# A change to a kernel

A Trainium2 kernel in raw Bass. Each change is traced through the code before it is run; then its result is given, and at the end why.

## The inputs

From the reference program:

~~~python
D_MODEL = 2048
BATCH = 1
SEQ = 256
DEPTH = 1
DEC_BATCH = 1
DEC_SEQ = 64
PAST_LEN = 512
CHUNK = 64
Q_BLOCK = 128
EPS = 1e-6
NEG_INF = -1e30
D_FF = 5632
DA_HEADS = 8
DA_HALF = 64
DA_HEAD_DIM = 2 * DA_HALF
DA_WIDTH = DA_HEADS * DA_HEAD_DIM
MLA_HEADS = 8
Q_LORA = 512
KV_LORA = 256
QK_NOPE = 128
QK_ROPE = 64
QK_HEAD = QK_NOPE + QK_ROPE
V_HEAD = 128
MLA_WIDTH = MLA_HEADS * V_HEAD
MIX_WIDTH = DA_WIDTH + MLA_WIDTH
IN_COLS = 3 * DA_WIDTH + Q_LORA + KV_LORA + QK_ROPE
ROPE_THETA = 10000.0
kernel_name = "hymba_diffattn_mla_macaron_stream"
_drawn_inputs = setup_inputs
def setup_inputs(seed: int = 0) -> dict:
    key = jax.random.key(seed)
    ks = jax.random.split(key, 32)
    f32 = jnp.float32
    L = DEPTH
    def nrm(k, shape, scale=1.0):
        return jax.random.normal(k, shape, f32) * scale
    def gain(k, n):
        return 1.0 + 0.05 * nrm(k, (L, n))
    return {
        "x_prompt": nrm(ks[0], (BATCH, SEQ, D_MODEL)),
        "x_sample": nrm(ks[1], (DEC_BATCH, DEC_SEQ, D_MODEL)),
        "cache_da_k": nrm(ks[2], (L, DEC_BATCH, PAST_LEN, DA_HEADS, DA_HEAD_DIM)),
        "cache_da_v": nrm(ks[3], (L, DEC_BATCH, PAST_LEN, DA_HEADS, DA_HEAD_DIM)),
        "cache_mla_ckv": nrm(ks[4], (L, DEC_BATCH, PAST_LEN, KV_LORA)),
        "cache_mla_krope": nrm(ks[5], (L, DEC_BATCH, PAST_LEN, QK_ROPE)),
        "ffn1_norm": gain(ks[6], D_MODEL),
        "ffn1_w_gate": nrm(ks[7], (L, D_MODEL, D_FF), D_MODEL ** -0.5),
        "ffn1_w_up": nrm(ks[8], (L, D_MODEL, D_FF), D_MODEL ** -0.5),
        "ffn1_w_down": nrm(ks[9], (L, D_FF, D_MODEL), D_FF ** -0.5),
        "mix_norm": gain(ks[10], D_MODEL),
        "w_in": nrm(ks[11], (L, D_MODEL, IN_COLS), D_MODEL ** -0.5),
        "da_lambda_q1": nrm(ks[12], (L, DA_HALF), 0.1),
        "da_lambda_k1": nrm(ks[13], (L, DA_HALF), 0.1),
        "da_lambda_q2": nrm(ks[14], (L, DA_HALF), 0.1),
        "da_lambda_k2": nrm(ks[15], (L, DA_HALF), 0.1),
        "da_subln": gain(ks[16], DA_HEAD_DIM),
        "mla_q_norm": gain(ks[17], Q_LORA),
        "mla_w_uq": nrm(ks[18], (L, Q_LORA, MLA_HEADS * QK_HEAD), Q_LORA ** -0.5),
        "mla_kv_norm": gain(ks[19], KV_LORA),
        "mla_w_ukv": nrm(ks[20], (L, KV_LORA, MLA_HEADS * (QK_NOPE + V_HEAD)), KV_LORA ** -0.5),
        "w_out": nrm(ks[21], (L, MIX_WIDTH, D_MODEL), MIX_WIDTH ** -0.5),
        "ffn2_norm": gain(ks[22], D_MODEL),
        "ffn2_w_gate": nrm(ks[23], (L, D_MODEL, D_FF), D_MODEL ** -0.5),
        "ffn2_w_up": nrm(ks[24], (L, D_MODEL, D_FF), D_MODEL ** -0.5),
        "ffn2_w_down": nrm(ks[25], (L, D_FF, D_MODEL), D_FF ** -0.5),
        "final_norm": 1.0 + 0.05 * nrm(ks[26], (D_MODEL,)),
    }
def setup_inputs(seed=0):
    import zlib
    import numpy as np
    out = dict(_drawn_inputs(seed))
    spreads = {}
    factors = {'cache_mla_krope': 2.711, 'da_lambda_q2': 8.0, 'mla_q_norm': 8.0, 'ffn2_norm': 3.25}
    for name, (base, spread) in spreads.items():
        noise = np.random.default_rng([zlib.crc32(name.encode()), seed]).standard_normal(out[name].shape)
        drawn = base * np.exp(spread * noise) if base else spread * noise
        out[name] = jnp.asarray(drawn.astype(out[name].dtype))
    for name, factor in factors.items():
        out[name] = (out[name] * factor).astype(out[name].dtype)
    return out
~~~

## The kernel

This version passes the check below. Parts that the changes do not touch are left out, as marked.

~~~python
from contextlib import ExitStack
import numpy as np
import concourse.bass as bass
from concourse import mybir
F32 = mybir.dt.float32
F32R = mybir.dt.float32r
ALU = mybir.AluOpType
ACT = mybir.ActivationFunctionType
AX_X = mybir.AxisListType.X
P = 128
D = 2048
KT = D // P
SEQ = 256
DEC = 64
T = SEQ + DEC
PAST = 512
CHUNK = 64
KEYS = PAST + DEC
F = 5632
UC = 512
# ... lines 21 to 26 left out
KVL = 256
ROPE = 64
QKH = DH + ROPE
# ... lines 30 to 36 stand in the diff
BIG = 1e30
SLOPES = [2.0 ** (-8.0 * (i + 1) / HEADS) for i in range(HEADS)]
HB = 4
RAW_SLOTS = 4
SPLIT_SLOTS = 2
TOK = [(0, P), (P, P), (SEQ, DEC)]
NTOK = T + PAST
Y_JOBS = [(j, t, r0, rows) for j in range(4) for t, (r0, rows) in enumerate(TOK)]
C_ID, C_STACK, C_SWAP = 0, 128, 192
C_COS, C_SIN, C_DIST, C_DISTS, C_ALL = 320, 640, 960, 1344, 1920
G_F1, G_MIX, G_F2, G_FIN, G_SUB, G_Q, G_KV, G_ALL = 0, 16, 32, 48, 64, 65, 69, 71
FFN_UNITS, FFN_GROUPS = 12 * PARTS, 6 * PARTS
# ... lines 49 to 57 left out
GR_Z = FFN_GROUPS
GR_OA = GR_Z + 8
# ... lines 60 to 68 left out
Z_TILE = [3, 0, 1, 2]
W_ALL = 15488
X_TOK, S_ROWS, S_LROWS = 0, 11904, 12032
# ... lines 72 to 78 stand in the diff
M_SQ2, M_CCT, M_CCKV, M_CKR, M_RT = 7168, 8704, 9728, 12608, 13120
M_WUKT, M_OLAT = M_P, M_AT + 768
M_CNEW, M_CTNEW = 8192, 8320
# ... lines 82 to 89 left out
def build(nc, x_prompt, x_sample, cache_k, cache_v, cache_ckv, cache_kr,
# ... lines 91 to 93 left out
          y_prompt, y_sample, k_prompt, v_prompt, ckv_prompt, kr_prompt,
          k_sample, v_sample, ckv_sample, kr_sample):
    ctx = ExitStack()
    with ctx:
        def sb(name, shape, dt):
            return ctx.enter_context(nc.sbuf_tensor(name, shape, dt))
        def sem(name):
            return ctx.enter_context(nc.semaphore(name))
# ... lines 102 to 109 left out
        work = sb("work", [P, W_ALL], F32)
# ... lines 111 to 119 left out
        ps = ctx.enter_context(nc.psum_tensor("ps", [P, 8, 512], F32))
        ident = tab[:, C_ID:C_ID + P]
# ... lines 122 to 132 left out
        ck_in = sem("ck_in")
# ... lines 134 to 141 left out
        drained = sem("drained")
# ... lines 143 to 153 left out
        mov_lo_done = sem("mov_lo_done")
# ... lines 155 to 163 left out
        up_tile = sem("up_tile")
        h_tile = sem("h_tile")
        h_hi_done = sem("h_hi_done")
# ... lines 167 to 172 stand in the diff
        biased = sem("biased")
        max_ready = sem("max_ready")
        exp_done = sem("exp_done")
        rows_ready = sem("rows_ready")
        prompt_ready = sem("prompt_ready")
        at_ready = sem("at_ready")
# ... lines 179 to 204 left out
        k_stored = sem("k_stored")
        v_stored = sem("v_stored")
# ... lines 207 to 226 left out
        def wk(at, n, rows=slice(0, P)):
            return work[rows, at:at + n]
        def wk3(at, a, b, rows=slice(0, P)):
            return work[rows, at:at + a * b].rearrange("p (a b) -> p a b", a=a)
        def p_at(h):
            return D_P3 if h % HB == HB - 1 else D_P + DPW * (h % 2)
        def x_part(q, t):
            r0, rows = TOK[t]
            cols = slice(UC * q, UC * q + UC)
            return x_prompt[0, r0:r0 + rows, cols] if t < 2 else x_sample[0, :, cols]
        def x_tokens(q, t):
            return wk(X_TOK + t * D + UC * q, UC, slice(0, TOK[t][1]))
        def x_bank(j):
            return 4 + j % 4
        def y_rows(n):
            j, t, r0, rows = Y_JOBS[n]
            return (y_prompt[0, r0:r0 + rows, UC * j:UC * j + UC] if t < 2
                    else y_sample[0, :, UC * j:UC * j + UC])
        def y_tokens(n):
            j, t, r0, rows = Y_JOBS[n]
            return wk(Y_TOK + t * D + UC * j, UC, slice(0, rows))
# ... lines 248 to 254 left out
        def half_free(g):
            return g - 1
        def scores_half(hf):
# ... lines 258 to 265 stand in the diff
                return n - JOB_CTOK
            hb, j = (n - JOB_KV) // JOB_HB, (n - JOB_KV) % JOB_HB
            return (4, 5, 6, 7, 3)[j] if j < J_K[2] else turned_half(HEADS + 2 * hb) + (0, 1, 2, 0)[j - J_K[2]]
# ... lines 269 to 287 left out
        def score_seg(at, width, b=0):
            if at >= 768:
                return ps[:, b + 2:b + 4, :].rearrange("p a b -> p (a b)")[:, at - 768:at - 768 + width]
# ... lines 291 to 296 stand in the diff
            def load(n, i, src, width=UC):
                if n >= RAW_SLOTS:
                    sp.wait_ge(lo_done, n - RAW_SLOTS + 1 + 12 * i)
                if n - RAW_SLOTS in U_UKV:
                    sp.wait_ge(job_ready, JOB_KV + JOB_HB * U_UKV.index(n - RAW_SLOTS) + J_UKT[1] + 1)
                dst = raw[:, n % RAW_SLOTS, :].rearrange("p (k c) -> p k c", k=UK)[:, :, 0:width]
                sp.dma_start(dst, src).then_inc(raw_in[n % RAW_SLOTS], 16)
            sp.dma_start(tab[:, 0:C_STACK], table[:, 0:C_STACK]).then_inc(id_in, 16)
            def x_load(q):
                for t in range(3):
                    sp.dma_start(x_tokens(q, t), x_part(q, t)).then_inc(x_in[q] if q else x_first[t], 16)
            def ffn_loads(u0, gate, up, down):
                if u0 == 0:
                    x_load(0)
                    for k in range(UK):
                        sp.dma_start(raw[:, 0, UC * k:UC * k + UC], gate[0, P * k:P * k + P, 0:UC]
# ... lines 313 to 321 left out
                if u0 == 0:
                    sp.dma_start(tab[:, C_STACK:C_ALL], table[:, C_STACK:C_ALL]).then_inc(tab_in, 16)
                with sp.Fori(0, PARTS - 1) as i:
# ... lines 325 to 333 left out
            def z_loads(z):
                for q in range(4):
                    n = U_Z + 4 * z + q
                    if z in (3, 6):
                        sp.wait_ge(lo_done, n - RAW_SLOTS + 1)
                        c = Z_COLS[z] + P * Z_TILE[q]
                        sp.dma_start(raw[:, n % RAW_SLOTS, :].rearrange("p (k c) -> p k c", k=KT),
                                     w_in[0, :, c:c + P].rearrange("(k p) c -> p k c", p=P)
# ... lines 342 to 349 stand in the diff
                n = U_UKV[hb]
                sp.wait_ge(lo_done, n - RAW_SLOTS + 1)
                sp.dma_start(raw[:, n % RAW_SLOTS, :].rearrange("p (k c) -> p k c", k=2),
# ... lines 353 to 358 left out
            for j in range(3):
                n = U_UQ + j
                sp.wait_ge(lo_done, n - RAW_SLOTS + 1)
                for k in range(UK):
# ... lines 363 to 366 left out
                    else:
                        dst = dst.rearrange("p (h c) -> p h c", c=DH)
                        src = uq[:, k, HB * (j - 1):HB * j, 0:DH]
                    sp.dma_start(dst, src).then_inc(raw_in[n % RAW_SLOTS], 16)
            for q in range(2):
                out_load(U_OA2 + q, q, 2)
            sp.wait_ge(n_out, 4)
            for k in range(2):
                sp.dma_start(wk3(M_WUV + HEADS * DH * k, HEADS, DH),
# ... lines 376 to 383 left out
            ffn_loads(U_F2, ffn2_gate, ffn2_up, ffn2_down)
            for n in range(Y_FIRST):
# ... lines 386 to 392 stand in the diff
        def _(pool):
            pool.memset(ones[:, :], 1.0).then_inc(ones_set, 1)
            pool.wait_ge(raw_in[0], 16)
            for c, v in enumerate((lq1, lq2, lk1, lk2)):
                pool.dma_start(wk(S_LROWS, HALF, slice(c, c + 1)), v).then_inc(lam_in, 16)
            for col, g, n in ((G_MIX, mix_norm[0], KT), (G_F2, ffn2_norm[0], KT), (G_FIN, final_norm, KT),
                              (G_SUB, da_subln[0], 1), (G_Q, q_norm[0], 4), (G_KV, kv_norm[0], 2)):
                pool.dma_start(wk(S_ROWS, P, slice(col, col + n)),
# ... lines 401 to 408 left out
            def scale_gate(f, i):
                pool.wait_ge(silu_done, PARTS * f + 1 + i)
                pool.tensor_tensor(wk3(F_GS, 4, T), wk3(F_GS, 4, T), R4, ALU.mult).then_inc(gate_scaled, 1)
            def store_tokens(at, width, col, dst_prompt, dst_sample, stored):
                for t, (r0, rows) in enumerate(TOK):
# ... lines 414 to 424 stand in the diff
                    cols = slice(UC * hf, UC * hf + UC)
                    if hf == 0:
# ... lines 427 to 439 stand in the diff
                             cache_ckv[0, 0].rearrange("(k p) c -> p k c", p=P)).then_inc(cc_in, 16)
                kr_src = cache_kr[0, 0].rearrange("(k p) c -> p k c", p=P)
                for half in range(2):
                    pool.dma_start(wk3(M_CKR, 4, P)[:, :, ROPE * half:ROPE * half + ROPE],
# ... lines 444 to 453 left out
        def _(act):
            def hi(n, i=0, cols=None):
# ... lines 456 to 458 left out
                if cols is None:
                    act.copy(w_hi[:, n % SPLIT_SLOTS, :], raw[:, n % RAW_SLOTS, :]).then_inc(hi_done, 1)
                else:
                    for c, (to, at, w) in enumerate(cols):
# ... lines 463 to 483 left out
            def ffn(f, u0, g0):
                def silu(i):
                    act.wait_ge(drained, (g0 + 3 + 6 * (i - 1)) if not isinstance(i, int) else (g0 + 1))
                    act.activation(wk(F_GS, 4 * T), wk(F_GS, 4 * T), ACT.Silu).then_inc(silu_done, 1)
                def split_h(g, i):
                    act.wait_ge(drained, g + 1 + 6 * i)
# ... lines 490 to 540 left out
                for k in range(4):
                    if k < 3:
                        act.wait_ge(h_tile, 3 * (PARTS * (f + 1) - 1) + k + 1)
                    else:
                        act.wait_ge(drained, g0 + FFN_GROUPS - 4)
                    act.copy(h_hi[:, T * k:T * k + T], wk(F_H + T * k, T)).then_inc(h_hi_done, 1)
                def last_steps(q):
                    act.wait_ge(drained, g0 + FFN_GROUPS - 4 + q + 1)
# ... lines 549 to 585 left out
            def out_steps(q):
                act.wait_ge(drained, GR_OB + 4 + q + 1)
# ... lines 588 to 597 left out
            def first_part_hi(n, k):
# ... lines 599 to 602 left out
                cols = slice(UC * k, UC * k + UC)
                act.copy(w_hi[:, n % SPLIT_SLOTS, cols], raw[:, n, cols]).then_inc(first_hi if k < UK - 1 else hi_done, 1)
# ... lines 605 to 631 left out
            def z_steps(z):
                for j in range(4):
# ... lines 634 to 637 left out
                    if z in (3, 6) and j == 2:
                        norm_root(z // 3, D_CKT, D_CV, 4 * T)
# ... lines 640 to 646 left out
            def drain_job(n, dst, src):
                act.wait_ge(job_ready, n + 1)
                act.copy(dst, src).then_inc(job_drained, 1)
            def exps(c, src, p, scale):
                act.wait_ge(max_ready, c + 1)
                st = stat[:, c % 2, :]
                for k, (a, w) in enumerate(SEGS):
# ... lines 654 to 657 left out
                act.wait_ge(n_mean, k)
                act.activation(wk(y, n), wk(v, n), ACT.Sqrt).then_inc(n_root, 1)
            def da_exps(h):
# ... lines 661 to 674 stand in the diff
                        d = slice(HALF * half, HALF * half + HALF)
                        last = act.copy(wk3(D_QD, 4, P, d)[:, :, DEC * half:DEC * half + DEC],
                                        wk3(D_QT, 4, T, d)[:, :, SEQ:T])
                    last.then_inc(qd_set, 1)
                if j == 3:
                    da_exps(HB * hf)
            for hf in range(2):
                for z in range(3 * hf, 3 * hf + 3):
# ... lines 683 to 690 stand in the diff
                    b = 4 * hf
                    act.copy(wk(D_AT, 384), ps[:, b, 0:384])
                    act.copy(wk(D_AT + 384, 512), ps[:, b + 1, :])
                    act.copy(wk(D_AT + 896, P), ps[:, b, 384:512]).then_inc(at_copied, 1)
                h0 = HB * hf
# ... lines 696 to 703 left out
                act.wait_ge(o_copied, h0 + HB)
                act.activation(wk(D_KT, 4 * T), wk(D_QT, 4 * T), ACT.Square).then_inc(n_sq, 1)
# ... lines 706 to 710 left out
            def latent_steps(j):
                if j == 1:
                    o_hi(0, D_O0)
                if j == 2:
                    act.wait_ge(drained, GR_Z + 7)
                    act.activation(wk(M_SQ, 4 * T), wk(M_CQ, 4 * T), ACT.Square).then_inc(n_sq, 1)
                    o_hi(1, D_O1)
                if j == 3:
                    drain_job(JOB_CC, wk(M_KR + T, PAST), ps[:, job_bank(JOB_CC), :])
# ... lines 720 to 723 left out
            act.wait_ge(drained, GR_Z + 8)
# ... lines 725 to 727 left out
            for a in range(2):
                drain_job(JOB_CC + 1 + a, wk(M_CCT + PAST * a, PAST), ps[:, job_bank(JOB_CC + 1 + a), :])
# ... lines 730 to 734 left out
            for t, (r0, rows) in enumerate(TOK):
                n = JOB_CTOK + t
                drain_job(n, wk(ctok_at(t), T, slice(0, rows)), ps[0:rows, job_bank(n), 0:T])
            act.wait_ge(job_drained, JOB_CTOK + 3)
            for t, (r0, rows) in enumerate(TOK):
# ... lines 740 to 742 left out
                act.dma_start(dc, wk(at, KVL, slice(0, rows))).then_inc(ctok_stored, 16)
                act.dma_start(dk, wk(at + KVL, ROPE, slice(0, rows))).then_inc(ctok_stored, 16)
# ... lines 745 to 748 left out
            act.copy(latents(h_hi)[:, :, 0:SEQ], wk3(M_CKV, 2, T)[:, :, 0:SEQ]).then_inc(n_hi, 1)
            act.copy(wk3(M_CNEW, 2, DEC), wk3(M_CKV, 2, T)[:, :, SEQ:T]).then_inc(n_hi, 1)
            next_hi(U_OA2 + 1)
            def mla_exps(c):
                act.wait_ge(at_ready, c)
                exps(c, lambda a, w: score_seg(a, w, pair_half((c - HEADS) // 2)), M_P, MLA_SCALE)
            def mla_copy(c):
                act.wait_ge(at_ready, c + 1)
# ... lines 757 to 768 left out
            for hb in range(2):
                jk, c0 = JOB_KV + JOB_HB * hb, HEADS + 2 * hb
                def drain_k(hh):
                    n = jk + J_K[hh]
                    drain_job(n, wk(M_KN + SEQ * hh, SEQ), ps[:, job_bank(n), 0:SEQ])
                def drain_v(t):
                    n = jk + J_V[t]
                    drain_job(n, wk(M_VM + UC * t, UC), ps[:, job_bank(n), :])
                for a in range(2):
                    drain_job(jk + J_UKT[a], wk(M_WUKT + UC * a, UC), ps[:, job_bank(jk + J_UKT[a]), :])
# ... lines 779 to 784 left out
                drain_job(jk + J_QABS, wk(M_QABS, UC), ps[:, job_bank(jk + J_QABS), :])
# ... lines 786 to 820 left out
        def _(dve):
# ... lines 822 to 840 left out
            def moving_lo(e, q, col):
# ... lines 842 to 845 left out
                last.then_inc(mov_lo_done, 1)
# ... lines 847 to 863 left out
            def ffn(f, u0, g0):
                def drain_gate(s, i, g):
                    dve.wait_ge(unit_used, s + 1 + 12 * i)
                    dve.tensor_tensor(wk3(F_GS, 4, T), bank4(g), R4, ALU.mult).then_inc(drained, 1)
                def drain_up_tile(i, k):
# ... lines 869 to 874 left out
                    dve.tensor_tensor(wk(F_H + T * k, T), bank4(g0 + 1)[:, k, :], wk(F_GS + T * k, T),
                                      ALU.mult).then_inc(h_tile if k < 3 else drained, 1)
# ... lines 877 to 880 left out
                def drain_down(s, i, g, q):
                    dve.wait_ge(unit_used, s + 1 + 12 * i)
                    dve.scalar_tensor_tensor(xT[:, 4 * q:4 * q + 4, :], bank4(g), 0.5, xT[:, 4 * q:4 * q + 4, :],
                                             ALU.mult, ALU.add).then_inc(drained, 1)
# ... lines 885 to 998 left out
            dve.memset(wk(X_TOK + 2 * D, D, slice(DEC, P)), 0.0).then_inc(x_padded, 1)
# ... lines 1000 to 1007 left out
            def first_part_lo(n, k):
                dve.wait_ge(first_hi if k < UK - 1 else hi_done, 3 * n + k + 1 if k < UK - 1 else n + 1)
                cols = slice(UC * k, UC * k + UC)
                dve.tensor_tensor(w_lo[:, n % SPLIT_SLOTS, cols], raw[:, n, cols],
                                  w_hi[:, n % SPLIT_SLOTS, cols].bitcast(F32), ALU.subtract).then_inc(first_lo if k < UK - 1 else lo_done, 1)
            def x_norm():
# ... lines 1014 to 1023 left out
                for t, (r0, rows) in enumerate(TOK):
                    last = dve.tensor_scalar(wk(F_ACC + P * t, P, slice(0, rows)), ones[0:rows, :],
# ... lines 1026 to 1044 left out
            def z_drain(z, dst, tiles=4):
                dve.wait_ge(unit_used, U_Z + 4 * z + 4)
                to, src, r = wk3(dst, tiles, T), bank4(GR_Z + z)[:, 0:tiles, :], over(rstd[:, :], tiles)
                if z in (0, 3):
                    dve.scalar_tensor_tensor(to, src, DA_SCALE, r, ALU.mult, ALU.mult).then_inc(drained, 1)
                else:
                    dve.tensor_tensor(to, src, r, ALU.mult).then_inc(drained, 1)
            def z_steps(z, before=None):
                for j in range(4):
# ... lines 1054 to 1057 left out
                    if z == 0 and j == 2:
                        norm_mean(1, 4 * ((GR_Z + 1) % 2))
# ... lines 1060 to 1062 left out
                        da_norm(z // 3 - 1, j)
                    if z in (4, 7):
                        da_norm(z // 3 - 1, 4 + j)
# ... lines 1066 to 1075 stand in the diff
                link(dve.reciprocal(st[:, 15:20], st[:, 10:15]))
                return st
            def maxes(c, prompt, sample, scale):
# ... lines 1079 to 1082 left out
                dve.tensor_scalar(st[:, 5:10], st[:, 0:5], -scale, None, ALU.mult).then_inc(max_ready, 1)
            def bias_and_max(h):
                if h == 0:
# ... lines 1086 to 1092 stand in the diff
                    dve.memset(wk(p + PW, P - DEC), 0.0)
                dve.scalar_tensor_tensor(wk3(p, 2, PH), over(tab[:, C_DIST:C_DIST + PH], 2), -SLOPES[h],
                                         ps[:, b:b + 2, 0:PH], ALU.mult, ALU.add)
                dve.scalar_tensor_tensor(wk(p + 768, PAST), tab[:, C_DISTS:C_DISTS + PAST], -SLOPES[h],
                                         ps[:, b + 2, :], ALU.mult, ALU.add)
                dve.scalar_tensor_tensor(wk(p + 768 + PAST, DEC), tab[:, C_DISTS + PAST:C_DISTS + KEYS], -SLOPES[h],
                                         ps[:, b, PH:PH + DEC], ALU.mult, ALU.add).then_inc(biased, 1)
                dve.wait_ge(biased, h + 1)
                st = stat[:, h % 2, :]
                pairs = wk3(p, 2, PH)
# ... lines 1103 to 1105 left out
            def da_norm(hf, j):
                if j == 1:
                    dve.wait_ge(n_sum, hf + 1)
                    dve.tensor_scalar(wk3(D_CKT, 4, T), ps[:, 4 * hf:4 * hf + 4, 0:T], 1.0 / DH, EPS, ALU.mult,
# ... lines 1110 to 1114 left out
                if j == 4:
                    newton(D_CKT, D_CV, D_KT, 4 * T)
                if j == 5:
                    y, a = wk(D_CV, 4 * T), wk(D_KT, 4 * T)
                    link(dve.scalar_tensor_tensor(y, a, 1.5, y, ALU.add, ALU.mult))
                    dve.scalar_tensor_tensor(wk(D_O1 if hf else D_O0, 4 * T), wk(D_QT, 4 * T),
                                             gains[:, G_SUB:G_SUB + 1], y, ALU.mult, ALU.mult).then_inc(n_out, 1)
            for hf in range(2):
# ... lines 1123 to 1130 left out
                z_drain(3 * hf + 1, D_KT)
# ... lines 1132 to 1138 left out
                z_drain(3 * hf + 2, D_VT)
# ... lines 1140 to 1153 left out
                def copy_o(h):
                    dve.wait_ge(o_ready, h + 1)
                    at, o = D_QT + T * (h % HB), ps[:, 4 * hf + 2 + h % 2, :]
                    dve.tensor_copy(wk(at + SEQ, DEC), o[:, SEQ:SEQ + DEC]).then_inc(o_split, 1)
# ... lines 1158 to 1206 left out
            def drain_out(s, g, c):
                dve.wait_ge(unit_used, s + 1)
                dve.tensor_tensor(xT[:, 4 * c:4 * c + 4, :], bank4(g), xT[:, 4 * c:4 * c + 4, :],
                                  ALU.add).then_inc(drained, 1)
# ... lines 1211 to 1233 left out
            for j in range(3):
                next_lo(U_UQ + j)
                dve.wait_ge(unit_used, U_UQ + j + 1)
                dve.tensor_copy(wk3((M_QR, M_QN, M_QN + 4 * T)[j], 4, T), bank4(GR_UQ + j)).then_inc(drained, 1)
            next_lo(U_OA2)
            dve.wait_ge(o_lo_done, 2)
            dve.memset(wk(M_CTNEW, KVL, slice(DEC, P)), 0.0).then_inc(pad_zero, 1)
            link(dve.memset(wk(M_QRD, 4 * P), 0.0))
            dve.wait_ge(swap_ready, 2)
            dve.tensor_tensor(wk3(M_RT, 4, T), bank4(GR_ROPE), over(sin, 4), ALU.mult).then_inc(drained, 1)
            link(dve.tensor_tensor(wk3(M_QR, 4, T), wk3(M_QR, 4, T), over(cos, 4), ALU.mult))
            dve.wait_ge(drained, GR_ROPE + 1)
# ... lines 1246 to 1251 left out
            dve.memset(wk(M_P + PW, P - DEC), 0.0).then_inc(pad_zero, 1)
# ... lines 1253 to 1257 left out
            def mask_and_max(c):
                dve.wait_ge(scores_ready, c + 1)
# ... lines 1260 to 1265 left out
            def mla_scale(c):
                st = inverse_sums(c)
                dve.wait_ge(at_ready, c)
# ... lines 1269 to 1271 left out
            def drain_fill(k):
                dve.wait_ge(fill_ready, k + 1)
                x = xT[:, 12 + k % 4, :]
                dve.tensor_tensor(x, ps[:, fill_bank(k), 0:T], x, ALU.add).then_inc(
                    fill_drained if k < 7 else drained, 1)
# ... lines 1277 to 1320 left out
        def _(pe):
# ... lines 1322 to 1325 left out
            def unit(n, i, g, gi, moving, first, last, tiles=4, tile_ready=None, frees=False, between=None,
# ... lines 1327 to 1329 left out
                if first and g >= 2:
                    pe.wait_ge(drained, half_free(g) + gi)
# ... lines 1332 to 1354 left out
            def from_x(u, i, g, gi, e=None, tile_done=None):
                for q in range(4):
                    if e is not None:
                        pe.wait_ge(mov_lo_done, 4 * (e - 1) + q + 1)
                        if q == 3:
                            pe.wait_ge(drained, g)
# ... lines 1361 to 1372 left out
            def spread_rstd():
# ... lines 1374 to 1383 left out
                pe.transpose(ps[0:HALF, 6, 0:4], wk(S_LROWS, HALF, slice(0, 4)), tab[0:4, 0:4]).then_inc(gains_turned, 1)
# ... lines 1385 to 1410 left out
            def turn_tile(j, t):
                r0 = TOK[t][0]
# ... lines 1413 to 1418 left out
            pe.transpose(ps[:, 0, 0:KT], wk(S_ROWS, P, slice(0, KT)), tab[0:KT, 0:KT]).then_inc(gains_turned, 1)
# ... lines 1420 to 1441 left out
            def z_unit(z, q):
                g = GR_Z + z
                if z == 0:
                    pe.wait_ge(mov_lo_done, q + 1)
                    if q == 3:
                        pe.wait_ge(drained, g)
                        add_up(1, 4 * ((g + 1) % 2))
                if z == 1 and q == 0:
                    pe.wait_ge(mean_ready, 1)
                if z == 2 and q == 0:
                    pe.wait_ge(lam_exp, 1)
                if z in (4, 7) and q == 0:
                    pe.wait_ge(n_mean, z // 3)
                if z in (3, 6):
                    z_tile(z, q, 0, KT)
                else:
                    unit(U_Z + 4 * z + q, 0, g, 0, mov(q), q == 0, q == 3, 4 if z < 7 else 3,
                         between={4: lambda: latent_sum(3, 0, M_SQ)} if z == 7 and q == 3 else None)
                if z == 1 and q == 0:
                    pe.wait_ge(drained, GR_Z + 1)
                    pe.wait_ge(lam_sq, 1)
                    pe.matmul(ps[:, 0, 0:2], ones[0:HALF, :], lamin[:, 4:6], start=True, stop=True).then_inc(lam_sum, 1)
                if z in (3, 6) and q == 1:
                    pe.wait_ge(n_sq, z // 3)
                    for a in range(4):
                        ins = pe.matmul(ps[:, 4 * (z // 3 - 1) + a, 0:T], ones[:, :], wk(D_KT + T * a, T),
                                        start=True, stop=True)
                    ins.then_inc(n_sum, 1)
                if z == 7 and q == 2:
                    pe.wait_ge(drained, GR_Z + 7)
                    pe.wait_ge(cc_in, 16 * 3)
                    for kt in range(4):
                        ins = pe.transpose(ps[:, job_bank(JOB_CC), P * kt:P * kt + P], wk(M_CKR + P * kt, P), ident)
                    ins.then_inc(job_ready, 1)
            def z_group(z, q0=0):
                for q in range(q0, 4):
                    z_unit(z, q)
            def latent_sum(k, bank, at):
                pe.wait_ge(n_folded, k - 2)
                pe.matmul(ps[:, bank, 0:T], ones[:, :], wk(at, T), start=True, stop=True).then_inc(n_sum, 1)
            for hf in range(2):
# ... lines 1483 to 1503 stand in the diff
                    hh, b = h % HB, scores_half(hf)
                    qd = wk(D_QD + P * hh, P)
                    pe.matmul(ps[:, b + 2, :], qd, wk(D_CKT + PAST * hh, PAST), start=True, stop=True)
                    pe.matmul(ps[:, b, PH:PH + DEC], qd, wk(D_KT + T * hh + SEQ, DEC), start=True, stop=True)
                    for at, rows, keys in ((0, slice(P, SEQ), SEQ), (SEQ, slice(0, P), P)):
                        for half in range(2):
                            d = slice(HALF * half, HALF * half + HALF)
                            q, k = wk(D_QT + T * hh, T, d), wk(D_KT + T * hh, T, d)
                            ins = pe.matmul(ps[:, b + half, at:at + keys], q[:, rows], k[:, 0:keys],
# ... lines 1513 to 1526 stand in the diff
                def da_transpose(h):
                    pe.wait_ge(prompt_ready, h + 1)
                    p = p_at(h)
                    for col, at in ((0, SEQ), (P, 0), (SEQ, P)):
                        pe.transpose(ps[:, 4 * hf, col:col + P], wk(p + at, P), ident)
                    pe.wait_ge(rows_ready, h + 1)
                    for kt in range(4):
                        pe.transpose(ps[:, 4 * hf + 1, P * kt:P * kt + P], wk(p + 768 + P * kt, P), ident)
                    pe.transpose(ps[:, 4 * hf, 384:512], wk(p + 768 + PAST, P), ident).then_inc(at_ready, 1)
# ... lines 1536 to 1542 stand in the diff
                    out = ps[:, 4 * hf + 2 + h % 2, :]
                    hd = P * (h % HB)
                    pe.matmul(out[:, 0:SEQ], wk(D_VTOK + hd, P), wk(D_AT, SEQ), start=True, stop=False)
                    pe.matmul(out[:, P:SEQ], wk(D_VTOK + UC + hd, P), wk(D_AT + SEQ, P), start=False, stop=True)
                    for kt in range(4):
                        pe.matmul(out[:, SEQ:SEQ + P], wk(D_CV + UC * kt + hd, P), wk(D_AT + 384 + P * kt, P),
                                  start=(kt == 0), stop=False)
                    pe.matmul(out[:, SEQ:SEQ + P], wk(D_VTOK + 2 * UC + hd, P), wk(D_AT + 896, P),
                              start=False, stop=True).then_inc(o_ready, 1)
# ... lines 1552 to 1558 stand in the diff
                da_values(h0)
                da_scores(h0 + 3)
                z_tile(3 * hf + 3, 0, 2, 5)
# ... lines 1562 to 1571 left out
                pe.wait_ge(biased, h0 + HB)
# ... lines 1573 to 1578 left out
            pe.wait_ge(job_drained, JOB_CC + 1)
            pe.wait_ge(o_lo_done, 2)
            out_unit(U_OA, GR_OA, 0, last=False)
            pe.wait_ge(drained, GR_Z + 8)
            pe.matmul(ps[:, 6, 0:T], swap, wk(M_KRAW, T), start=True, stop=True).then_inc(swap_ready, 1)
            latent_sum(4, 7, M_SQ2)
            for a in range(2):
                for kt in range(4):
                    ins = pe.transpose(ps[:, job_bank(JOB_CC + 1 + a), P * kt:P * kt + P],
                                       wk(M_CCKV + KVL * kt + P * a, P), ident)
                ins.then_inc(job_ready, 1)
# ... lines 1590 to 1592 left out
            pe.wait_ge(job_drained, JOB_CTOK)
            out_unit(U_OA + 2, GR_OA + 1, 0, last=False)
            pe.wait_ge(drained, GR_OA + 1)
            pe.wait_ge(n_out, 4)
            for t, (r0, rows) in enumerate(TOK):
                b = job_bank(JOB_CTOK + t)
                for a in range(2):
                    pe.transpose(ps[0:rows, b, P * a:P * a + P], wk(M_CKV + T * a + r0, rows), ident)
                pe.matmul(ps[0:rows, b, KVL:KVL + ROPE], wk(M_KR + r0, rows), tab[:, C_ID:C_ID + ROPE],
                          start=True, stop=True).then_inc(job_ready, 1)
            out_unit(U_OA + 3, GR_OA + 1, 1, first=False)
            pe.wait_ge(job_drained, JOB_CTOK + 3)
# ... lines 1605 to 1607 left out
            pe.wait_ge(drained, GR_UQ + 2)
# ... lines 1609 to 1617 left out
            def mla_scores(c):
                hb, pr = (c - HEADS) // 2, c - HEADS
                jk, b = JOB_KV + JOB_HB * hb, pair_half(hb)
                if pr % 2:
                    pe.wait_ge(exp_done, c)
                    pe.wait_ge(job_drained, jk + J_K[3] + 1)
                else:
                    pe.wait_ge(job_drained, jk + J_K[1] + 1)
# ... lines 1626 to 1641 left out
                if pr % 2 == 0:
                    pe.wait_ge(job_drained, jk + J_QABS + 1)
# ... lines 1644 to 1648 left out
                ins.then_inc(scores_ready, 1)
            def mla_transpose(c):
# ... lines 1651 to 1657 left out
                pe.transpose(ps[:, b, 384:512], wk(M_P + 768 + PAST, P), ident).then_inc(at_ready, 1)
# ... lines 1659 to 1684 left out
            for hb in range(2):
# ... lines 1686 to 1688 left out
                if hb == 0:
                    pe.wait_ge(drained, GR_ROPE + 1)
# ... lines 1691 to 1695 left out
                def ukt_job(a):
# ... lines 1697 to 1702 left out
                    ins.then_inc(job_ready, 1)
                def key_job(hh):
# ... lines 1705 to 1714 left out
                    ins.then_inc(job_ready, 1)
                def lowered_queries():
                    j = jk + J_QABS
                    if hb == 0:
                        pe.wait_ge(drained, GR_OA2 + 1)
                    pe.wait_ge(job_drained, jk + J_UKT[1] + 1)
# ... lines 1721 to 1725 left out
                    ins.then_inc(job_ready, 1)
                def value_job(t):
                    j, t0 = jk + J_V[t], P * t
                    if t == 1:
                        pe.wait_ge(job_drained, jk + J_K[2] + 1)
# ... lines 1731 to 1736 left out
                    ins.then_inc(job_ready, 1)
# ... lines 1738 to 1764 left out
                pe.wait_ge(job_drained, jk + JOB_HB)
# ... lines 1766 to 1774 left out
            pe.wait_ge(drained, GR_OA3 + 1)
# ... lines 1776 to 1781 left out
            def y_job(n):
                j, t, r0, rows = Y_JOBS[n]
# ... lines 1784 to 1842 left out
~~~

## The check

Each version is built for the chip and then run in the instruction-level simulator with its race detector on. The run must end, and the outputs must be finite and agree with the reference within bounds. A version can fail by a data race, a semaphore race, a deadlock, NaN or inf, wrong values, a read of memory that it has not written, or a refusal by the build. The simulator fills memory that was never written with NaN and refuses most reads of bytes that still belong to an earlier tile.

## Change 1, to the kernel above

~~~diff
--- before.py
+++ after.py
@@ -30,7 +30,7 @@
 ROPE_THETA = 10000.0
 EPS = 1e-6
 LAM_INIT = 0.2
-JOB_CC, JOB_CTOK, JOB_KV = 20, 23, 26
+JOB_CC, JOB_CTOK, JOB_KV = 6, 9, 12
 DA_SCALE = HALF ** -0.5
 MLA_SCALE = QKH ** -0.5
 NEG = -1e30
@@ -72,7 +72,8 @@
 F_GS, F_H, F_SQ, F_ACC, F_V, F_T = 6144, 7424, 8704, 9984, 11264, 11584
 D_QT, D_KT, D_VTOK, D_CKT, D_CV, D_P, D_AT, D_P3, D_CST, D_O0 = (
     0, 1280, 2560, 4096, 6144, 8192, 11008, 12032, 12160, 14208)
-D_VT, D_KTOK, D_O1, D_QD = D_CST, D_P, D_P, D_CST + 1280
+D_VT, D_KTOK, D_O1, D_QD = D_CST, D_VTOK, D_P, D_CST + 1280
+SQ = 32
 M_QN, M_QR, M_KN, M_WUV, M_VM, M_KR, M_P, M_AT = 0, 2560, 3840, 5120, 7168, 10752, 11584, 12992
 M_CQ, M_CKV, M_KRAW, M_SQ, M_V, M_Y, M_T, M_CTOK = 0, 3840, 4480, 4800, 6080, 6400, 6720, 11584
 M_QABS, M_QRD = 14400, 14976
@@ -167,6 +168,8 @@
         h_lo_done = sem("h_lo_done")
         job_ready = sem("job_ready")
         job_drained = sem("job_drained")
+        ckt_ready = sem("ckt_ready")
+        ktok_ready = sem("ktok_ready")
         qd_zero = sem("qd_zero")
         qd_set = sem("qd_set")
         scores_ready = sem("scores_ready")
@@ -258,8 +261,8 @@
             return 4 * (1 - hf)
         def job_bank(n):
             if n < JOB_CC:
-                hf, m = n // 10, n % 10
-                return scores_half(hf) + m % 4 if m < 7 else 4 * hf + (2, 3, 2)[m - 7]
+                hf, t = n // 3, n % 3
+                return 4 * hf + (2, 3, 2)[t]
             if n < JOB_CTOK:
                 return (1, 4, 5)[n - JOB_CC]
             if n < JOB_KV:
@@ -291,6 +294,11 @@
             return ps[:, b + at // PH, at % PH:at % PH + width]
         def block_of(w, r0, c0, width=UC):
             return w[0, bass.ds(r0, UK * P), bass.ds(c0, width)].rearrange("(k p) c -> p k c", p=P)
+        def squares(at, n, fb, h):
+            part = wk(at, HB * SQ * n, slice(SQ * fb, SQ * fb + SQ))
+            return part.rearrange("p (h b j) -> p h b j", h=HB, j=SQ)[:, h, :, :]
+        def square_rows(dram, hf, fb, h):
+            return dram[0, 0].rearrange("(b i) h d -> i h b d", i=SQ)[:, HB * hf + h, :, SQ * fb:SQ * fb + SQ]
         block = ctx.enter_context(nc.Block())
         @block.sync
         def _(sp):
@@ -342,8 +350,20 @@
                                      ).then_inc(raw_in[n % RAW_SLOTS], 16)
                     else:
                         load(n, 0, block_of(w_in, UC * q, Z_COLS[z], Z_WIDTH[z]), Z_WIDTH[z])
+            def cache_load(hf):
+                for h in range(HB):
+                    for fb in range(4):
+                        sp.dma_start(squares(D_CST, PAST // SQ, fb, h),
+                                     square_rows(cache_k, hf, fb, h)).then_inc(ck_in, 16)
             for z in range(8):
                 z_loads(z)
+                if z == 0:
+                    sp.wait_ge(mov_lo_done, 4)
+                    cache_load(0)
+                if z == 3:
+                    sp.wait_ge(scores_ready, HB)
+                    sp.wait_ge(job_drained, 3)
+                    cache_load(1)
             def out_load(n, rows, cols):
                 load(n, 0, block_of(w_out, UC * rows, UC * cols))
             def ukv_load(hb):
@@ -386,7 +406,7 @@
                 sp.wait_ge(y_odd if n % 2 else y_even, n // 2 + 1)
                 sp.dma_start(y_rows(n), y_tokens(n)).then_inc(y_stored, 16)
             sp.wait_ge(y_stored, 16 * 12)
-            sp.wait_ge(k_stored, 16 * 6)
+            sp.wait_ge(k_stored, 16 * 48)
             sp.wait_ge(v_stored, 16 * 6)
             sp.wait_ge(ctok_stored, 16 * 6)
         @block.gpsimd
@@ -414,11 +434,8 @@
                     dst = (dst_prompt[r0:r0 + rows, col:col + width] if t < 2
                            else dst_sample[:, col:col + width])
                     pool.dma_start(dst, wk(at[t], width, slice(0, rows))).then_inc(stored, 16)
-            kp = k_prompt[0, 0].rearrange("s h d -> s (h d)")
-            ks = k_sample[0, 0].rearrange("s h d -> s (h d)")
             vp = v_prompt[0, 0].rearrange("s h d -> s (h d)")
             vs = v_sample[0, 0].rearrange("s h d -> s (h d)")
-            ck = cache_k[0, 0].rearrange("s h d -> s (h d)").rearrange("(k p) c -> p k c", p=P)
             cv = cache_v[0, 0].rearrange("s h d -> s (h d)").rearrange("(k p) c -> p k c", p=P)
             def mix_traffic():
                 for hf in range(2):
@@ -427,13 +444,17 @@
                         pool.wait_ge(mov_lo_done, 4)
                     else:
                         pool.wait_ge(n_out, 1)
-                    pool.dma_start(wk3(D_CST, 4, UC), ck[:, :, cols]).then_inc(ck_in, 16)
                     pool.dma_start(wk3(D_CV, 4, UC), cv[:, :, cols]).then_inc(cv_in, 16)
-                    pool.wait_ge(job_drained, 10 * hf + 3)
-                    store_tokens([D_KTOK + UC * t for t in range(3)], UC, UC * hf, kp, ks, k_stored)
-                    pool.wait_ge(job_drained, 10 * hf + 7)
-                    pool.memset(wk(D_QD, UC), 0.0).then_inc(qd_zero, 1)
-                    pool.wait_ge(job_drained, 10 * hf + 10)
+                    pool.wait_ge(ktok_ready, hf + 1)
+                    for fb in range(4):
+                        for h in range(HB):
+                            pool.dma_start(square_rows(k_prompt, hf, fb, h),
+                                           squares(D_KTOK, T // SQ, fb, h)[:, 0:SEQ // SQ, :]).then_inc(k_stored, 16)
+                        for b in range(DEC // SQ):
+                            part = wk(D_KTOK, HB * T, slice(SQ * fb, SQ * fb + SQ)).rearrange("p (h c) -> p h c", h=HB)
+                            pool.dma_start(k_sample[0, 0, SQ * b:SQ * b + SQ, HB * hf:HB * hf + HB, SQ * fb:SQ * fb + SQ],
+                                           part[:, :, SEQ + SQ * b:SEQ + SQ * b + SQ]).then_inc(k_stored, 16)
+                    pool.wait_ge(job_drained, 3 * hf + 3)
                     store_tokens([D_VTOK + UC * t for t in range(3)], UC, UC * hf, vp, vs, v_stored)
                 pool.wait_ge(o_copied, 8)
                 pool.dma_start(wk3(M_CCKV, 4, KVL),
@@ -661,14 +682,7 @@
                 p = p_at(h)
                 exps(h, lambda a, w: wk(p + a, w), p, 1.0)
             def job_steps(hf, j):
-                if j == 1:
-                    for t, (r0, rows) in enumerate(TOK):
-                        n = 10 * hf + t
-                        drain_job(n, wk(D_KTOK + UC * t, UC, slice(0, rows)), ps[0:rows, job_bank(n), :])
                 if j == 2:
-                    for hh in range(HB):
-                        n = 10 * hf + 3 + hh
-                        drain_job(n, wk(D_CKT + PAST * hh, PAST), ps[:, job_bank(n), :])
                     act.wait_ge(qd_zero, hf + 1)
                     act.wait_ge(drained, GR_Z + 3 * hf + 1)
                     for half in range(2):
@@ -683,8 +697,9 @@
                     z_steps(z)
                 if hf == 1:
                     act.wait_ge(v_stored, 16 * 3)
+                act.wait_ge(k_stored, 16 * 24 * (hf + 1))
                 for t, (r0, rows) in enumerate(TOK):
-                    n = 10 * hf + 7 + t
+                    n = 3 * hf + t
                     drain_job(n, wk(D_VTOK + UC * t, UC), ps[:, job_bank(n), :])
                 def da_copy(h):
                     act.wait_ge(at_ready, h + 1)
@@ -1066,10 +1081,24 @@
                         if j == 1:
                             dve.wait_ge(n_out, z // 3)
                             z_drain(z - 1, before)
+                    if z in (2, 5) and j == 0:
+                        turn_keys(z // 3)
+                    if z in (2, 5) and j == 1:
+                        turn_cache(z // 3)
                     if z in (2, 5) and j == 3:
                         bias_and_max(HB * (z // 3))
                     if z == 7:
                         latent_steps(j)
+            def turn_cache(hf):
+                dve.wait_ge(ck_in, 16 * 16 * (hf + 1))
+                dve.transpose(wk(D_CKT, HB * PAST), wk(D_CST, HB * PAST)).then_inc(ckt_ready, 1)
+                dve.wait_ge(ckt_ready, hf + 1)
+                dve.memset(wk(D_QD, UC), 0.0).then_inc(qd_zero, 1)
+            def turn_keys(hf):
+                dve.wait_ge(drained, GR_Z + 3 * hf + 2)
+                if hf == 1:
+                    dve.wait_ge(v_stored, 16 * 3)
+                dve.transpose(wk(D_KTOK, HB * T), wk(D_KT, HB * T)).then_inc(ktok_ready, 1)
             def inverse_sums(c):
                 dve.wait_ge(exp_done, c + 1)
                 st = stat[:, c % 2, :]
@@ -1086,7 +1115,6 @@
                     dve.wait_ge(tab_in, 16)
                 p, b = p_at(h), scores_half(h // HB)
                 dve.wait_ge(scores_ready, h + 1)
-                dve.wait_ge(k_stored, 16 * 3 * (h // HB + 1))
                 if h >= 2:
                     dve.wait_ge(at_ready, h - 2 if h % HB == HB - 1 else h - 1)
                 if h % HB != 2:
@@ -1483,21 +1511,13 @@
                 z_group(3 * hf, 1 if hf else 0)
                 z_group(3 * hf + 1)
                 def turn_tokens(n0, at):
-                    for t, (r0, rows) in enumerate(TOK):
-                        if n0 % 10 and t == 2:
+                    for t, (r0, _) in enumerate(TOK):
+                        if t == 2:
                             pe.wait_ge(job_drained, n0 + 1)
-                        rows = P if n0 % 10 else rows
                         for hh in range(HB):
-                            ins = pe.transpose(ps[0:rows, job_bank(n0 + t), P * hh:P * hh + P],
-                                               wk(at + T * hh + r0, rows), ident)
+                            ins = pe.transpose(ps[:, job_bank(n0 + t), P * hh:P * hh + P],
+                                               wk(at + T * hh + r0, P), ident)
                         ins.then_inc(job_ready, 1)
-                def turn_cache(hh):
-                    n = 10 * hf + 3 + hh
-                    if hh:
-                        pe.wait_ge(job_drained, n - 3)
-                    for kt in range(4):
-                        ins = pe.transpose(ps[:, job_bank(n), P * kt:P * kt + P], wk(D_CST + UC * kt + P * hh, P), ident)
-                    ins.then_inc(job_ready, 1)
                 def da_scores(h):
                     if h > HB * hf:
                         pe.wait_ge(biased, h)
@@ -1513,14 +1533,10 @@
                                             start=True, stop=True)
                     ins.then_inc(scores_ready, 1)
                 z_unit(3 * hf + 2, 0)
+                z_unit(3 * hf + 2, 1)
+                z_unit(3 * hf + 2, 2)
                 pe.wait_ge(drained, GR_Z + 3 * hf + 2)
-                turn_tokens(10 * hf, D_KT)
-                z_unit(3 * hf + 2, 1)
-                pe.wait_ge(ck_in, 16 * (hf + 1))
-                for hh in range(HB):
-                    turn_cache(hh)
-                z_unit(3 * hf + 2, 2)
-                pe.wait_ge(job_drained, 10 * hf + 7)
+                pe.wait_ge(ckt_ready, hf + 1)
                 pe.wait_ge(qd_set, hf + 1)
                 da_scores(HB * hf)
                 z_unit(3 * hf + 2, 3)
@@ -1536,7 +1552,7 @@
                 def da_values(h):
                     pe.wait_ge(at_copied, h + 1)
                     if h == HB * hf:
-                        pe.wait_ge(job_drained, 10 * hf + 10)
+                        pe.wait_ge(job_drained, 3 * hf + 3)
                         pe.wait_ge(cv_in, 16 * (hf + 1))
                     if h >= 2:
                         pe.wait_ge(o_copied, h - 1)
@@ -1552,7 +1568,7 @@
                 h0 = HB * hf
                 da_scores(h0 + 1)
                 pe.wait_ge(drained, GR_Z + 3 * hf + 3)
-                turn_tokens(10 * hf + 7, D_VT)
+                turn_tokens(3 * hf, D_VT)
                 da_transpose(h0)
                 z_tile(3 * hf + 3, 0, 0, 2)
                 da_scores(h0 + 2)
~~~

### Trace

**1. Hunks in order.**
- `JOB_CC, JOB_CTOK, JOB_KV` go from 20, 23, 26 to 6, 9, 12.
- `D_KTOK` moves from `D_P` (8192) to `D_VTOK` (2560). `SQ = 32` is new.
- Semaphores `ckt_ready` and `ktok_ready` are new.
- `job_bank` below `JOB_CC` has three V jobs per half, in banks `4*hf + (2,3,2)`.
- `squares` and `square_rows` are 32x32 block views of SBUF and DRAM.
- `cache_load(hf)` is new on SP: 16 DMAs into `D_CST`, incrementing `ck_in`. Half 0 comes after `z_loads(0)`, half 1 after `z_loads(3)`.
- The final `k_stored` wait becomes 16*48.
- Pool loses the `ck` load, the row-form K stores and the `D_QD` memset. It gains block K stores.
- ACT loses the K and cache drains and gains `wait_ge(k_stored, 16*24*(hf+1))`.
- DVE gains `turn_keys` and `turn_cache`. `bias_and_max` loses its `k_stored` wait.
- PE loses the token and cache transposes for K, and its waits are renumbered.

**2. Job numbering.** Each half has jobs 3hf..3hf+2, six in all, and `JOB_CC = 6`. The CC jobs are 6, 7, 8, CTOK is 9..11 and KV starts at 12. The differences 3 and 3 match the old 20, 23, 26. `turn_tokens(3*hf, D_VT)` waits `job_drained >= 3hf+1` before t=2 reuses bank 4hf+2. The numbering is consistent.

**3. Layout of the cache blocks.** Does the DVE transpose give [feature, key]? The destination at partition 32fb+i, column 512h+32b+j receives K[32b+i, h, 32fb+j]. The Trainium skill (VectorE) describes the DVE transpose as a grid of independently transposed 32x32 blocks. Partition 32fb+j, column 512h+32b+i then holds that value, which is feature by key, as `D_CKT + PAST*hh` expects. The operands are fp32 SBUF tiles of 128x2048, whole multiples of 32.

**4. Layout of the key stores.** `turn_keys` maps 4*320 = 1280 columns of `D_KT` into 2560..3840, inside `D_VTOK`'s 1536. Prompt tokens use b=0..7 of 10, and sample blocks sit at 256 and 288. The stores number 4*(4+2) = 24 per half and 48 in total, so the waits at 384 and 768 agree.

**5. Semaphores shared by the two halves.** Can half 1 satisfy a half-0 wait?
- `ck_in`: `turn_cache(0)` waits for 256. The second load is issued only after `scores_ready >= 4`, and PE reached that through `ckt_ready >= 1`. The increments are separated.
- `k_stored`: half 1's stores need `ktok_ready = 2`. That follows DVE's `wait_ge(v_stored, 48)`, hence `job_drained 3`, hence ACT's wait for 384. These are separated too.

**6. Reuse of `D_KTOK` / `D_VTOK`.** ACT's V drains overwrite 2560..4096 only after `k_stored` 384 or 768. `turn_keys(1)` overwrites V tokens of half 0. The pool's store reads are closed by `v_stored 48`, and PE's `da_values(3)` read by `copy_o(3)`, which has waited `o_ready >= 4` earlier on DVE.

**7. `D_QD` at 13440..13952.** It lies inside `D_CST`. `turn_cache` waits for its own `ckt_ready` before the memset, so the transpose's read has finished. Half 0's QD readers end at `scores_ready 4`, for which SP waits.

**8. A loop of waits?** SP stops before `z_loads(4)` for `scores_ready 4` and `job_drained 3`. PE's path to score 3 uses `z_tile(3, 0, 0, 2)`, a z=3 weight that is already requested. ACT's `job_drained 3` needs `k_stored 384`, which needs `ktok_ready 1` from DVE's z=2, j=0. Nothing printed there needs a z=4 weight. The lines with the exact look-ahead are left out, but no cycle appears in the printed ones.

**9. Removed `k_stored` wait in `bias_and_max`.** It guarded `D_P` while K tokens lived at 8192. They are now at 2560, so that reason is gone.

**10. What else lies in `D_CST` when half 1 loads?** The constants give `D_P3` = 12032 and `D_CST` = 12160. `p_at(h)` returns `D_P3` for `h % HB == HB - 1`, that is h=3 and h=7. The two slots at `D_P` fill 8192..11008, so one slot is 1408 columns, and head 3's scores occupy 12032..13440. The load covers 12160..14208. The overlap is columns 12160..13440, 1280 columns on all partitions.

**11. Are head 3's accesses ordered with that load?** SP's gate is:
- `sp.wait_ge(scores_ready, HB)`: PE has finished the score matmuls of head 3 into PSUM.
- `sp.wait_ge(job_drained, 3)`: ACT has drained the V jobs, so `D_VT` is free.

DVE's `bias_and_max(3)` does `dve.wait_ge(scores_ready, 4)` and only then writes `wk3(p, 2, PH)`, `wk(p + 768, PAST)` and the last segment, with p = 12032. ACT's `exps(3)` then rewrites that slot, and PE's `da_transpose(3)` reads `wk(p + at, P)` and `wk(p + 768 + P*kt, P)`. All of this comes after `scores_ready` 4, the same event that releases the 16 DMAs. SP waits for none of `biased`, `exp_done` or `at_ready` of head 3.

**12. Could something close it indirectly?** `job_drained 3` concerns V tokens. Its PE side, `turn_tokens(0, D_VT)`, is issued before `da_scores(2)` and `da_scores(3)`, so it cannot imply that head 3's transpose is done. The DMAs are issued right after the two waits, and `z_loads(3)` ahead of them waits only on `lo_done` of units up to z=2. The Trainium skill (the architecture page) says engines are independent and synchronise only through semaphores. The earlier code issued this load from pool after `n_out >= 1`, which follows every half-0 attention step. That guard has gone.

**13. Half 0's load.** It follows `mov_lo_done 4`, the same gate as before, and `D_P3` is first written after `ckt_ready 1`. Only half 1 is exposed.

**14. Weighing.** The fault met first is an unordered write pair: SP's cache DMA for half 1 into 12160..13440 against DVE's bias writes for head 3. ACT's and PE's accesses to the same slot follow. The gate semaphore is the one that starts both sides, so no schedule orders them. Corrupted probabilities and a corrupted half-1 cache would also follow, but the race detector should report the overlap first.

Verdict before the run: it fails with a data race (chance of passing: 4 in 100).

### Result

The version failed with a data race.

~~~text
RaceCondition: Single-core race (core 0)
WRITE(work) without proper synchronization with prior op WRITE(work) that updates ck_in to 272, but this WRITE only waited on ck_in >= 256. The prior op is SDMA packets on HWDGE queue of SP (qSPDynamicHW) engines 0,1,2,3,4,5,6,7,8,9,10,11,12,13,14,15 (#181 on engine 0).
Prior Instruction I-231 :  SP DMACopy wait:S[job_drained]>=3 out=[dt.float32@work_set+12160:[[15488, 32], [32, 16], [1, 32]]] in=[dt.float32@in_cache_da_k_set+512:[[1024, 32], [32768, 16], [1, 32]]] queue=qSPDynamicHW mode=Copy oob_is_err=True cce_op=AluOpType.bypass single_packet=False ant_dge_precooked=True  update:S[ck_in]+=16
Current Instruction I-1843 : DVE TensorScalarPtr out=[dt.float32@work_set+12032:[[15488, 128], [1, 768]]] in=[dt.float32@tab_set+960:[[1920, 128], [0, 2], [1, 384]], -0.0625, dt.float32@ps_set+2048:[[4096, 128], [512, 2], [1, 384]]] op0=AluOpType.mult reverse0=False op1=AluOpType.add reverse1=False apply_transpose=False is_tensor_scalar_addr=False is_scalar_tensor_tensor=True is_tensor_tensor_scan=False negate_second_output=False 
~~~

## Trying a fix

Steps 10 and 11 found this. I-231 is `cache_load(1)`, head 0, block 0, writing from 12160; its completion takes `ck_in` from 256 to 272. I-1843 is DVE's bias write for head 3 at 12032 to 12800. SP must wait for that slot's last reader, `da_transpose(3)`.

~~~diff
--- before.py
+++ after.py
@@ -362,5 +362,5 @@
                     cache_load(0)
                 if z == 3:
-                    sp.wait_ge(scores_ready, HB)
+                    sp.wait_ge(at_ready, HB)
                     sp.wait_ge(job_drained, 3)
                     cache_load(1)
~~~

`at_ready` 4 follows head 3's bias, exponentials, scaling and transposes, and PE's score reads of `D_QD` before them, so the replaced wait is implied. The risk is a deadlock: `z_loads(4)` now waits longer, but half 0's attention needs no z=4 weight in the printed lines. The left-out look-ahead and the untested half-1 transposes and stores weigh against it somewhat. Chance of passing: 81 in 100.

The patched version passed the check.

The run confirms that `at_ready` 4 orders the load after head 3's use of its slot, and that the longer wait before `z_loads(4)` causes no deadlock in the simulator; the patched version was not run on a chip. The patch cures the fault. It gives up the overlap of this load with head 3's softmax and transposes, and it also holds back the loads of `z_loads(4)` that SP issues behind it. The lines that increment `prompt_ready` and `rows_ready` are left out, so that `at_ready` 4 follows the scaling is not shown by the printed code; the pass supports it. Pool, which still waits for `n_out` 1, would be another, later place to issue the load; that was not tried.

## Why change 1 failed

The rule, read from the message and the code: a semaphore value that releases two writers orders neither after the other. Before the change, Pool issued this load after `n_out` 1, which follows half 0's attention. The Trainium skill (TensorE) has matmuls completing in program order, and a transpose there is a matmul, so the last transpose's increment covers the earlier reads.

A chip would be exposed too: no semaphore stands between SP's DMAs and head 3's accesses there either. Wrong values there are not run.

The trace in hindsight. The forecast was right. Steps 10 and 11 decided it, and both hold: the message confirms the write pair. Step 6's order of `copy_o(3)` before `turn_keys(1)` on DVE and step 8's look-ahead rest on left-out lines. The pass of the patched version supports both for the simulator, along with the job renumbering, the block layouts and the store counts. The corruption in step 14 is not run. The trace named no second fault, and the run showed none.

To carry over. When a load into an aliased buffer gets a new gate, list every tenant of the destination columns and check that the gate follows the last access of each. A wait for the same semaphore value that also starts one tenant's writer does not by itself order the load after that writer.
